# A change to a kernel

A Trainium2 kernel in Tile for eight cores. Each change is traced through the code before it is run; then its result is given, and at the end why.

## The inputs

From the reference program:

~~~python
D_MODEL = 1024
BATCH = 1
SEQ = 128
DEPTH = 2
DEC_BATCH = 1
DEC_SEQ = 512
PAST_LEN = 128
GRID_W = 64
N_MIXERS = 2
N_ATTN_LAYERS = (DEPTH + 1) // 2
N_POOL_LAYERS = DEPTH // 2
HEAD_DIM = 128
N_HEADS = D_MODEL // HEAD_DIM
N_KV_HEADS = N_HEADS // 4
QKV_DIM = (N_HEADS + 2 * N_KV_HEADS) * HEAD_DIM
ROPE_THETA = 10000.0
Q_BLOCK = 128
POOL_WINDOWS = (2, 4, 8, 16)
N_POOL_GROUPS = len(POOL_WINDOWS)
POOL_GROUP_DIM = D_MODEL // N_POOL_GROUPS
N_EXPERTS = 16
CAPACITY_FACTOR = 2
D_FF_EXPERT = D_MODEL
N_MOD = 6
EPS = 1e-6
kernel_name = "hybrid_dit_attn_pool_ecmoe_step"
_drawn_inputs = setup_float32
def setup_float32(seed: int = 0) -> dict:
    key = jax.random.key(0)
    ks = jax.random.split(key, 20)
    f32 = jnp.float32
    nrm = lambda k, shape, s: jax.random.normal(k, shape, f32) * s
    return {
        "x_prompt": nrm(ks[0], (BATCH, SEQ, D_MODEL), 1.0),
        "x_sample": nrm(ks[1], (DEC_BATCH, DEC_SEQ, D_MODEL), 1.0),
        "cache_k": nrm(ks[2], (DEC_BATCH, N_ATTN_LAYERS, PAST_LEN, N_KV_HEADS, HEAD_DIM), 1.0),
        "cache_v": nrm(ks[3], (DEC_BATCH, N_ATTN_LAYERS, PAST_LEN, N_KV_HEADS, HEAD_DIM), 1.0),
        "c": nrm(ks[4], (DEC_BATCH, D_MODEL), 1.0),
        "c_ctx": nrm(ks[5], (D_MODEL,), 1.0),
        "norm1": 1.0 + nrm(ks[6], (DEPTH, D_MODEL), 0.01),
        "norm2": 1.0 + nrm(ks[7], (DEPTH, D_MODEL), 0.01),
        "w_ada": nrm(ks[8], (DEPTH, D_MODEL, N_MOD * D_MODEL), D_MODEL ** -0.5),
        "b_ada": nrm(ks[9], (DEPTH, N_MOD * D_MODEL), 0.01),
        "w_qkv": nrm(ks[10], (N_ATTN_LAYERS, D_MODEL, QKV_DIM), D_MODEL ** -0.5),
        "q_norm": 1.0 + nrm(ks[11], (N_ATTN_LAYERS, HEAD_DIM), 0.01),
        "k_norm": 1.0 + nrm(ks[12], (N_ATTN_LAYERS, HEAD_DIM), 0.01),
        "w_o": nrm(ks[13], (N_ATTN_LAYERS, N_HEADS * HEAD_DIM, D_MODEL), (N_HEADS * HEAD_DIM) ** -0.5),
        "w_pool": nrm(ks[14], (N_POOL_LAYERS, N_POOL_GROUPS, POOL_GROUP_DIM, POOL_GROUP_DIM), POOL_GROUP_DIM ** -0.5),
        "pool_scale": 1.0 + nrm(ks[15], (N_POOL_LAYERS, D_MODEL), 0.1),
        "w_router": nrm(ks[16], (DEPTH, D_MODEL, N_EXPERTS), D_MODEL ** -0.5),
        "w_e_gate": nrm(ks[17], (DEPTH, N_EXPERTS, D_MODEL, D_FF_EXPERT), D_MODEL ** -0.5),
        "w_e_up": nrm(ks[18], (DEPTH, N_EXPERTS, D_MODEL, D_FF_EXPERT), D_MODEL ** -0.5),
        "w_e_down": nrm(ks[19], (DEPTH, N_EXPERTS, D_FF_EXPERT, D_MODEL), D_FF_EXPERT ** -0.5),
    }
def setup_float32(seed=0):
    import zlib
    import numpy as np
    out = dict(_drawn_inputs(seed))
    spreads = {}
    factors = {'norm1': 4.55, 'q_norm': 6.544, 'k_norm': 6.173, 'norm2': 7.172}
    for name, (base, spread) in spreads.items():
        noise = np.random.default_rng([zlib.crc32(name.encode()), seed]).standard_normal(out[name].shape)
        drawn = base * np.exp(spread * noise) if base else spread * noise
        out[name] = __import__('jax').numpy.asarray(drawn.astype(out[name].dtype))
    for name, factor in factors.items():
        out[name] = (out[name] * factor).astype(out[name].dtype)
    return out
def setup_inputs():
    return {k: jnp.asarray(v).astype(jnp.bfloat16) for k, v in setup_float32(0).items()}
~~~

## The kernel

This version passes the check below. Parts that the changes do not touch are left out, as marked.

~~~python
import numpy as np
import concourse.bass as bass
from concourse import mybir
F32 = mybir.dt.float32
F16 = mybir.dt.float16
BF16 = mybir.dt.bfloat16
ALU = mybir.AluOpType
ACTF = mybir.ActivationFunctionType
AX = mybir.AxisListType
ET = mybir.EngineType
G8 = [list(range(8))]
ALL = ("core_a", "core_b", "hbm")
D = 1024
NR = 112
CX = slice(0, 32)
LT = slice(32, 112)
EPS = 1e-6
NW = 7
FLY = 4
def input_shard_spec():
    return {
        "w_ada": (None, None, ALL),
        "b_ada": (None, ALL),
        "w_e_gate": (None, ALL, None, None),
        "w_e_up": (None, ALL, None, None),
        "w_e_down": (None, ALL, None, None),
    }
def row_tokens(c):
    ctx = [*range(16 * c - 8, 16 * c), *range(16 * c + 16, 16 * c + 24), *range(16 * c, 16 * c + 16)]
    lat = [*(64 * c + 4 * p + q for q in range(4) for p in range(16)), *range(64 * c - 8, 64 * c), *range(64 * c + 64, 64 * c + 72)]
    return [(1, t) for t in ctx] + [(0, t) for t in lat]
def tables():
    rope = np.zeros((8, 128, 2 * NR), np.float32)
    sel = np.zeros((8, 128, 5, NR), np.float32)
    pool = np.zeros((8, 128, 4, NR), np.float32)
    inv = 10000.0 ** (-np.arange(32, dtype=np.float64) / 32)
    for c in range(8):
        toks = row_tokens(c)
        for r, (is_ctx, t) in enumerate(toks):
            n = 128 if is_ctx else 512
            ok = 0 <= t < n
            if is_ctx:
                rope[c, :, r] = 1.0
            else:
                ar, ac = (t // 64) * inv, (t % 64) * inv
                rope[c, :, r] = np.concatenate([np.cos(ar), np.cos(ar), np.cos(ac), np.cos(ac)])
                rope[c, :, NR + r] = np.concatenate([-np.sin(ar), np.sin(ar), -np.sin(ac), np.sin(ac)])
            if ok:
                if is_ctx:
                    sel[c, t, 0, r] = 1.0
                else:
                    sel[c, t // 4, 1 + t % 4, r] = 1.0
                for g, w in enumerate((2, 4, 8, 16)):
                    lo, hi = max(t - w // 2, 0), min(t + w - w // 2, n)
                    for k, (kc, kt) in enumerate(toks):
                        if kc == is_ctx and 0 <= kt < n:
                            if lo <= kt < hi:
                                pool[c, k, g, r] += 1.0 / (hi - lo)
                            if kt == t:
                                pool[c, k, g, r] -= 1.0
    p = np.arange(128)
    iota = np.concatenate([1000 + np.arange(64), np.arange(16)]).astype(np.float32)
    core16 = np.concatenate([sel.reshape(8, 128, 5 * NR), pool.reshape(8, 128, 4 * NR), np.broadcast_to(iota, (8, 128, 80))], 2)
    ids = np.stack([4 * p + q for q in range(4)], 1)
    flat = ids.T.reshape(-1)
    ties = [np.where(flat[None, 128 * q :] < ids[:, q : q + 1], -2e-38, 0.0) for q in range(4)]
    ties.append(2e-38 * np.sign(p[None, :] - p[:, None]))
    pick = np.zeros((128, 2, 128), np.float32)
    for j in range(2):
        pick[2 * (p // 16) + j, j, p] = 1.0
    all16 = np.concatenate([*ties, pick.reshape(128, 256)], 1)
    perm = np.zeros((128, 128), np.float32)
    perm[p ^ 32, p] = 1.0
    slotv = np.stack([p % 16, *(1000 + 16 * q + p % 16 for q in range(4))], 1)
    off = np.zeros((128, 5, 2), np.float32)
    for q in range(4):
        off[:, 1 + q] = 1000 + 128 * q + (63.5 if q == 3 else 0)
    mask = np.zeros((128, 2), np.float32)
    mask[LT, 0] = 1
    mask[CX, 1] = 1
    maskt = np.zeros((128, 128), np.float32)
    maskt[0:2] = mask.T
    all32 = np.concatenate([np.eye(128), perm, slotv, off.reshape(128, 10), mask, maskt], 1)
    return core16, all16, all32, rope
def vcol(v, n, t, w):
    return v[:, 4 * n : 4 * n + 4, t : t + 1].broadcast_to([128, 4, w])
def kernel(tc, ins, outs):
    from contextlib import ExitStack
    import ml_dtypes
    nc = tc.nc
    V, A, P, T, S = nc.vector, nc.scalar, nc.gpsimd, nc.tensor, nc.sync
    core16, all16, all32, rope_np = tables()
    SYNC = mybir.DependencyInfo(mybir.DependencyClass.Sync, mybir.DependencyReason.DATA)
    pid = nc.partition_id()
    with ExitStack() as es:
        const = es.enter_context(tc.tile_pool(name="const", bufs=1))
        wpool = es.enter_context(tc.tile_pool(name="wexp", bufs=1))
        banks = ExitStack()
        psum = [es.enter_context(tc.tile_pool(name="psa", bufs=4, space=bass.MemoryType.PSUM))]
        pss = banks.enter_context(tc.tile_pool(name="pss", bufs=2, space=bass.MemoryType.PSUM))
        turn = [0]
        x = const.tile([128, 8, NR], F32, name="x")
        ea = es.enter_context(ExitStack())
        at = ea.enter_context(tc.tile_pool(name="attn", bufs=1))
        es.enter_context(tc.manual_schedule(engines={ET.PE, ET.DVE, ET.Activation, ET.Pool, ET.SP}))
        def ps(dtype=F32):
            turn[0] += 1
            return psum[turn[0] % len(psum)].tile([128, 512 if dtype == F32 else 1024], dtype, name="ps", tag="ps")
        def ps2():
            return pss.tile([128, 1024], F32, name="ps2", tag="ps2")
        flying = []
        def load(out, in_, after=None):
            i = S.dma_start(out=out, in_=in_)
            if after is not None:
                tc.add_manual_dep(i.ins, after.ins.name, SYNC, reason="exchange first")
            if len(flying) >= FLY:
                tc.add_manual_dep(i.ins, flying[-FLY].ins.name, SYNC, reason="few in flight")
            flying.append(i)
            return i
        def const_tab(name, arr, dt, npdt):
            t = const.tile(list(arr.shape), dt, name=name)
            return t, nc.inline_tensor(np.ascontiguousarray(arr.astype(npdt)), name="tab_" + name)
        craw = const.tile([128, 2, 8], BF16, name="craw")
        S.dma_start(out=craw[:, 0, :], in_=ins["c"][0].rearrange("(p k) -> p k", k=8))
        S.dma_start(out=craw[:, 1, :], in_=ins["c_ctx"][:].rearrange("(p k) -> p k", k=8))
        c32, c32d = const_tab("c32", all32, F32, np.float32)
        xb = at.tile([NR, D], BF16, name="xb")
        xs, xp = ins["x_sample"][0], ins["x_prompt"][0]
        xown = xs[bass.ds(pid * 64, 64), :].rearrange("(p q) f -> q p f", q=4)
        A.dma_start(out=xb[32:64, :], in_=xown[0:2])
        A.dma_start(out=xb[64:96, :], in_=xown[2:4])
        A.dma_start(out=xb[16:32, :], in_=xp[bass.ds(pid * 16, 16), :])
        A.dma_start(out=xb[96:104, :], in_=xs[bass.ds(((pid * 8 + 63) & 63) * 8, 8), :])
        badv = at.tile([28, 128], BF16, name="badv")
        P.dma_start(out=badv[0:12, :], in_=ins["b_ada"].rearrange("l (b p) -> (l b) p", p=128))
        P.dma_start(out=xb[0:8, :], in_=xp[bass.ds(((pid * 2 + 15) & 15) * 8, 8), :])
        P.dma_start(out=xb[8:16, :], in_=xp[bass.ds(((pid * 2 + 2) & 15) * 8, 8), :])
        P.dma_start(out=xb[104:112, :], in_=xs[bass.ds(((pid * 8 + 8) & 63) * 8, 8), :])
        A.preload_act_table_set("silu_and_others")
        wada = at.tile([128, 8, 768], BF16, name="wada", tag="wada")
        w0v = ins["w_ada"][0].rearrange("(p k) n -> p k n", k=8)
        S.dma_start(out=wada[:, 0:2, :], in_=w0v[:, 0:2, :])
        S.dma_start(out=c32[:, 0:128], in_=c32d[:, 0:128])
        for h in range(1, 4):
            S.dma_start(out=wada[:, 2 * h : 2 * h + 2, :], in_=w0v[:, 2 * h : 2 * h + 2, :])
        vecs = at.tile([64, 128], BF16, name="vecs")
        P.dma_start(out=badv[12:28, :], in_=ins["norm1"].rearrange("l (b p) -> (l b) p", p=128))
        for a, b, src in ((0, 1, ins["q_norm"]), (1, 2, ins["k_norm"]), (2, 18, ins["norm2"]), (18, 26, ins["pool_scale"])):
            P.dma_start(out=vecs[a:b, :], in_=src.rearrange("l (b p) -> (l b) p", p=128))
            if a == 1:
                P.dma_start(out=c32[:, 128:401], in_=c32d[:, 128:401])
        idf, pmat, slotv, off, mask2, maskt = (c32[:, a:b] for a, b in ((0, 128), (128, 256), (256, 261), (261, 271), (271, 273), (273, 401)))
        rope = at.tile([128, 2, NR], F32, name="rope")
        roped = nc.inline_tensor(np.ascontiguousarray(rope_np.astype(np.float32)), name="ropetab")
        P.dma_start(out=rope[:], in_=roped[bass.ds(pid, 1), :, :].squeeze(0).rearrange("p (a b) -> p a b", a=2))
        wqv = ins["w_qkv"][0].rearrange("(k p) n -> p k n", p=128)
        wkv = wpool.tile([128, 8, D], BF16, name="wkv", tag="we", bufs=NW)
        ckb = at.tile([128, 256], BF16, name="ckb")
        P.dma_start(out=ckb[:], in_=ins["cache_k"][0, 0].rearrange("t h d -> t (h d)"))
        cvb = at.tile([128, 256], BF16, name="cvb")
        P.dma_start(out=cvb[:], in_=ins["cache_v"][0, 0].rearrange("t h d -> t (h d)"))
        eps = const.tile([128, 1], F32, name="eps")
        V.memset(eps[:], EPS)
        ones = const.tile([128, 128], BF16, name="ones")
        V.memset(ones[:], 1.0)
        mhalf = const.tile([128, 1], BF16, name="mhalf")
        V.memset(mhalf[:], -0.5)
        onef = const.tile([128, 128], F32, name="onef")
        V.memset(onef[:], 1.0)
        sil = const.tile([128, 2, 8], F32, name="sil")
        A.activation(out=sil[:], in_=craw[:], func=ACTF.Silu)
        A.preload_act_table_set("natural_log_exp_and_others")
        silT = const.tile([128, 8, 4], BF16, name="silT")
        silv = sil[:].rearrange("p a k -> p k a")
        V.tensor_copy(silT[:, :, 0:2], silv)
        V.tensor_tensor(out=silT[:, :, 2:4], in0=silv, in1=silT[:, :, 0:2], op=ALU.subtract)
        idb = const.tile([128, 128], BF16, name="idb")
        V.tensor_copy(idb[:], idf)
        idh = const.tile([128, 128], F16, name="idh")
        P.tensor_copy(idh[:], idf)
        def rsqrt(out, in_, n):
            A.activation(out=out, in_=in_, func=ACTF.Ln, scale=1.0 / n, bias=eps[0 : in_.shape[0], :])
            A.activation(out=out, in_=out, func=ACTF.Exp, scale=-0.5)
# ... lines 184 to 186 left out
        ss0 = at.tile([NR, 1], F32, name="ss0")
        xnr = wpool.tile([NR, D], F32, name="xnr", tag="we", bufs=NW)
        A.activation(out=xnr[:], in_=xb[:], func=ACTF.Square, accum_out=ss0[:])
        rs0 = at.tile([NR, 1], F32, name="rs0")
        rsqrt(rs0[:], ss0[:], D)
        V.tensor_scalar(out=xnr[:], in0=xb[:], scalar1=rs0[:], scalar2=None, op0=ALU.mult)
        V.tensor_copy(x[:].rearrange("p a b -> p (a b)"), px[:, 0 : 8 * NR])
        def ada_mm(pm, ks):
            for k in ks:
                for b in range(6):
                    T.matmul(pm[:, 4 * b : 4 * b + 4], lhsT=wada[:, k, 128 * b : 128 * b + 128], rhs=silT[:, k, :], start=(k == 0 and b == 0), stop=(k == 7 and b == 5))
        def heads_psum(H, n=NR):
            return ps()[:, 0 : n * H].rearrange("p (a b) -> p a b", b=n)
        def normed_transposed(n):
            pxv = heads_psum(4)
            for k in range(4):
                T.transpose(pxv[:, k, :], xnr[:, 512 * n + 128 * k : 512 * n + 128 * k + 128], idf[0:NR, 0:NR])
            return pxv
        vec = const.tile([128, 54], F32, name="vec")
# ... lines 206 to 213 left out
        def late_vectors():
            pv = ps(BF16)
            T.transpose(pv[:, 0:26], vecs[0:26, :], idb[0:26, 0:26])
            V.tensor_copy(vec[:, 28:54], pv[:, 0:26])
            return pv
        def rope_tables():
            pg = ps()
            T.matmul(pg[:, 0:2], lhsT=pmat, rhs=vec[:, 28:30], start=True, stop=True)
            gp = at.tile([128, 2], F32, name="gp")
            V.tensor_copy(gp[:], pg[:, 0:2])
            for i in (1, 0):
                ct = at.tile([128, NR], F32, name=f"ct{i}")
                st = at.tile([128, NR], F32, name=f"st{i}")
                P.tensor_scalar(out=ct[:], in0=rope[:, 0, :], scalar1=vec[:, 28 + i : 29 + i], scalar2=None, op0=ALU.mult)
                P.tensor_scalar(out=st[:], in0=rope[:, 1, :], scalar1=gp[:, i : i + 1], scalar2=None, op0=ALU.mult)
                tabs[i] = (ct, st)
        tabs = {}
        mods, A1, A2 = [], [], []
        ada_mine = [const.tile([128, 12], F32, name=f"mine{l}") for l in range(2)]
        ada_all = [const.tile([128, 8, 12], F32, name=f"mods{l}") for l in range(2)]
        def ada_send(l, pm, cc, sem):
            pmv = pm[:, 0:24].rearrange("p (b t) -> p b t", t=4)
            mine = ada_mine[l]
            mv = mine[:].rearrange("p (b t) -> p b t", t=2)
            V.tensor_tensor(out=mv, in0=pmv[:, :, 0:2], in1=vec[:, 6 * l : 6 * l + 6].unsqueeze(2).broadcast_to([128, 6, 2]), op=ALU.add)
            i = V.tensor_tensor(out=mv, in0=pmv[:, :, 2:4], in1=mv, op=ALU.add)
            n = cc.remote_dma_broadcast_einops(ada_all[l][:], mine[:], remote_sem=sem, repeat="R p f -> S p R f")
            cc.wait_inc(sem, n, acquire=[ada_all[l][:]])
            return i
        def ada_scales(l, which):
            m = ada_all[l][:].rearrange("p r (b t) -> p (r b) t", t=2)
            if not which:
                mods.append(m)
            at_, v0 = ((8, 12), (32, 30))[which]
            a = const.tile([128, 8, 2], F32, name=f"a{at_}{l}")
            nv = vec[:, v0 + 8 * l : v0 + 8 * l + 8].unsqueeze(2).broadcast_to([128, 8, 2])
            V.scalar_tensor_tensor(out=a[:], in0=m[:, at_ : at_ + 8, :], scalar=1.0, in1=nv, op0=ALU.add, op1=ALU.mult)
            (A2 if which else A1).append(a)
        def warm(n):
            pj = ps()
            for _ in range(n):
                T.matmul(pj[:].rearrange("p (a b) -> p a b", a=4), lhsT=ones[:], rhs=ones[:].unsqueeze(1).broadcast_to([128, 4, 128]), start=True, stop=True)
        V_all = at.tile([128, 5, 256], F16, name="V_all")
        kT = at.tile([128, 8, 2, 2, 80], F16, name="kT")
        with tc.collective(replica_groups=G8, sems=4, shared_outs=[ada_all[0][:], V_all[:], kT[:], ada_all[1][:]]) as cc:
# ... lines 259 to 265 left out
            wq = wpool.tile([128, 8, D], BF16, name="wq", tag="we", bufs=NW)
            for h in range(4):
                load(wq[:, :, 256 * h : 256 * h + 256], wqv[:, :, 256 * h : 256 * h + 256])
            h1 = at.tile([128, 8, NR], F32, name="h1")
            h1T = at.tile([128, 2, 8, NR], F16, name="h1T")
# ... lines 271 to 284 left out
            def projT(pv, w, heads, ks, by_head=False):
                loops = [(i, k) for k in ks for i in range(len(heads))] if not by_head else [(i, k) for i in range(len(heads)) for k in ks]
                for i, k in loops:
                    for hl in range(2):
                        c = heads[i]
                        T.matmul(pv[:, i, :], lhsT=w[:, k, c : c + 128], rhs=h1T[:, hl, k, :], start=(k == 0 and hl == 0 and i == 0), stop=(k == 7 and hl == 1 and i == len(heads) - 1))
            def rotate_pe(pv, H, nm):
                qf = at.tile([128, H, NR], F32, name="qf" + nm, bufs=2)
                A.copy(qf[:], pv)
                prv = heads_psum(H)
                T.matmul(prv, lhsT=pmat, rhs=qf[:], start=True, stop=True)
                return qf, prv
            def rotate_mul(qf, prv, which, H, nm):
                ct, st = tabs[which]
                t1 = at.tile([128, H, NR], F32, name="t1" + nm)
                P.tensor_tensor(out=t1[:], in0=qf[:], in1=ct[:].unsqueeze(1).broadcast_to([128, H, NR]), op=ALU.mult)
                V.tensor_tensor(out=qf[:], in0=prv, in1=st[:].unsqueeze(1).broadcast_to([128, H, NR]), op=ALU.mult)
                V.tensor_tensor(out=qf[:], in0=qf[:], in1=t1[:], op=ALU.add)
            pk = heads_psum(2)
            projT(pk, wkv, [0, 128], range(8))
            kf = at.tile([128, 2, NR], F32, name="qfk")
            A.copy(kf[:], pk)
            sqk = at.tile([128, 2, NR], F32, name="sqk")
            A.activation(out=sqk[:], in_=pk, func=ACTF.Square)
            pv_ = ps()
            def vproj(ks):
                for k in ks:
                    for hl in range(2):
                        T.matmul(pv_[0:NR, 0:256], lhsT=h1T[:, hl, k, :], rhs=wkv[:, k, 256:512], start=(k == 0 and hl == 0), stop=(k == 7 and hl == 1))
# ... lines 314 to 317 left out
            rsk = at.tile([128, 2, NR], F32, name="rsk")
# ... lines 319 to 321 left out
            kTm = at.tile([128, 2, 2, 80], F16, name="kTm")
            V.tensor_copy(kTm[:, :, 0, :], kf[:, :, 16:96])
            ksent = V.tensor_tensor(out=kTm[:, :, 1, :], in0=kf[:, :, 16:96], in1=kTm[:, :, 0, :], op=ALU.subtract)
            n = cc.remote_dma_broadcast_einops(kT[:].rearrange("p r a b c -> p r (a b c)"), kTm[:].rearrange("p a b c -> p (a b c)"), remote_sem=cc.sems[2], repeat="R p f -> S p R f")
            cc.wait_inc(cc.sems[2], n, acquire=[kT[:]])
            lsc = const.tile([128, 1], F32, name="lsc")
            V.memset(lsc[:], float(np.log(128.0 ** -0.5)))
            ML = 107
            A0 = (0, 107, 213)
            qlat = at.tile([128, 2, 8, 80], F16, name="qlat")
            qctx = at.tile([128, 2, 8, 32], F16, name="qctx")
            rq = at.tile([128, 2, 4], F32, name="rq")
            qst = {}
            def q_squares(g, pq):
                sl = at.tile([128, 4, 80], F32, name="sql")
                sc = at.tile([128, 4, 32], F32, name="sqc")
                A.activation(out=sl[:], in_=pq[:, :, LT], func=ACTF.Square)
                A.activation(out=sc[:], in_=pq[:, :, CX], func=ACTF.Square)
                return sl, sc
            def q_pe(g, pq):
                qf, prv = rotate_pe(pq, 4, "q")
                sl, sc = q_squares(g, pq)
                prs = ps()
                slf = sl[:].rearrange("p a b -> p (a b)")
                for t, a in enumerate(A0):
                    T.matmul(prs[0:ML, t : t + 1], lhsT=slf[:, a : a + ML], rhs=onef[:, 0:1], start=True, stop=True)
                T.matmul(prs[:, 3:4], lhsT=sc[:].rearrange("p a b -> p (a b)"), rhs=onef[:, 0:1], start=True, stop=True)
                qst[g] = qf, prv, prs
            def q_post(g):
                qf, prv, prs = qst[g]
                rotate_mul(qf, prv, 0, 4, "q")
            def q_norms(g):
                for rows, cols in ((slice(0, ML), slice(0, 3)), (slice(0, 128), slice(3, 4))):
                    o = rq[rows, g, cols]
                    A.activation(out=o, in_=qst[g][2][rows, cols], func=ACTF.Ln, scale=1.0 / 128, bias=eps[rows, :])
                    A.activation(out=o, in_=o, func=ACTF.Exp, scale=-0.5, bias=lsc[rows, :])
            def q_split(g):
                hs = slice(4 * g, 4 * g + 4)
                qf = qst[g][0]
                A.copy(qlat[:, 0, hs, :], qf[:, :, LT])
                A.copy(qctx[:, 0, hs, :], qf[:, :, CX])
                V.tensor_tensor(out=qlat[:, 1, hs, :], in0=qf[:, :, LT], in1=qlat[:, 0, hs, :], op=ALU.subtract)
                V.tensor_tensor(out=qctx[:, 1, hs, :], in0=qf[:, :, CX], in1=qctx[:, 0, hs, :], op=ALU.subtract)
            def q_heads(g):
                return [512 * g + 128 * i for i in range(4)]
            ckT = at.tile([128, 2, 128], BF16, name="ckT")
# ... lines 368 to 380 left out
            vh = at.tile([NR, 256], F16, name="vh")
            A.copy(vh[:], pv_[0:NR, 0:256])
            n = cc.remote_dma_broadcast_einops(V_all[:], vh[16:96, :], remote_sem=cc.sems[1], repeat="R (q p) f -> S (R p) q f", sizes=dict(q=5))
            cc.wait_inc(cc.sems[1], n, acquire=[V_all[:]])
            q_norms(0)
            wrb = const.tile([128, 2, 8, 16], BF16, name="wrb")
            P.dma_start(out=wrb[:], in_=ins["w_router"].rearrange("l (k p) e -> p l k e", p=128))
            cc16 = const.tile([128, 1088], F16, name="cc16")
            c16d = nc.inline_tensor(np.ascontiguousarray(core16.astype(np.float16)), name="core16")
            P.dma_start(out=cc16[:], in_=c16d[bass.ds(pid, 1), :, :].squeeze(0))
            ca16 = const.tile([128, 1664], BF16, name="ca16")
# ... lines 392 to 397 left out
            oT = at.tile([128, 8, NR], F16, name="oT")
            PT = [at.tile([128, 5, 320], F16, name="pT", bufs=2) for _ in range(2)]
            PC = [at.tile([128, 128], F16, name="pcT", bufs=2) for _ in range(2)]
# ... lines 401 to 417 left out
            def soft_max(i):
                g, t = tiles[i]
                s = st8[i]
                M, w = (128, 128) if t == 3 else (ML, 640)
                mx = at.tile([128, 1], F32, name="mx", bufs=3)
                V.reduce_max(out=mx[0:M], in_=s[0:M, 0:w], axis=AX.X)
                nb = at.tile([128, 1], F32, name="nb", bufs=3)
                rr = rq[0:M, g, t : t + 1]
                V.scalar_tensor_tensor(out=nb[0:M], in0=mx[0:M], scalar=-1.0, in1=rr, op0=ALU.mult, op1=ALU.mult)
                st8[i] = s, nb, rr
            def soft_exp(i):
                g, t = tiles[i]
                s, nb, rr = st8[i]
                M, w = (128, 128) if t == 3 else (ML, 640)
                pe = at.tile([128, 640], F16, name="pe", bufs=3)
                sm = at.tile([128, 1], F32, name="sm", bufs=3)
                A.activation(out=pe[0:M, 0:w], in_=s[0:M, 0:w], func=ACTF.Exp, bias=nb[0:M], scale=rr, accum_out=sm[0:M])
                st8[i] = pe, sm
            RI = [at.tile([128, 448], F32, name="ri")] * 2
            pri = {}
            def transp(i):
                g, t = tiles[i]
                pe, sm = st8.pop(i)
                M, w = (128, 128) if t == 3 else (ML, 640)
                pt = ps(F16)
                ptv = pt[:, 0:640].rearrange("p (a b) -> p a b", a=5)
                for q in range(w // 128):
                    T.transpose(ptv[:, q, 0:M], pe[0:M, 128 * q : 128 * q + 128], idh[0:M, 0:M])
                return ptv
            def inverse(i, sm):
                M = 128 if tiles[i][1] == 3 else ML
                V.reciprocal(out=sm[0:M], in_=sm[0:M])
                dg = at.tile([128, 128], F32, name="dg", bufs=2)
                P.tensor_scalar(out=dg[0:M, 0:M], in0=idf[0:M, 0:M], scalar1=sm[0:M], scalar2=None, op0=ALU.mult)
                return dg
            def keep(i, ptv):
                g, t = tiles[i]
                if t == 3:
                    V.tensor_copy(PC[g][:], ptv[:, 0, :])
                else:
                    a0 = A0[t]
                    A.copy(PT[g][:, 0:3, a0 : a0 + ML], ptv[:, 0:3, 0:ML])
                    V.tensor_copy(PT[g][:, 3:5, a0 : a0 + ML], ptv[:, 3:5, 0:ML])
            def spread(i, dg):
                g, t = tiles[i]
                M = 128 if t == 3 else ML
                c0 = 320 if t == 3 else A0[t]
                if t == 0:
                    pri[g] = ps()
                T.matmul(pri[g][:, c0 : c0 + M], lhsT=onef[0:M, :], rhs=dg[0:M, 0:M], start=True, stop=True)
            def flat(g, c=slice(0, 448)):
                A.copy(RI[g][:, c], pri[g][:, c])
            def pv_mul(g):
                dsl = slice(128 * g, 128 * g + 128)
                po = ps()
                for q in range(5):
                    T.matmul(po[:, 0:320], lhsT=V_all[:, 1 + q, dsl] if q < 4 else cvb[:, dsl], rhs=PT[g][:, q, :], start=(q == 0), stop=(q == 4))
                T.matmul(po[:, 320:448], lhsT=V_all[:, 0, dsl], rhs=PC[g][:], start=True, stop=True)
                return po
            def pv_div(g, po):
                hs = slice(4 * g, 4 * g + 4)
                ri = RI[g]
                V.tensor_tensor(out=oT[:, hs, LT], in0=po[:, 0:320].rearrange("p (a b) -> p a b", a=4), in1=ri[:, 0:320].rearrange("p (a b) -> p a b", a=4), op=ALU.mult)
                V.tensor_tensor(out=oT[:, hs, CX], in0=po[:, 320:448].rearrange("p (a b) -> p a b", a=4), in1=ri[:, 320:448].rearrange("p (a b) -> p a b", a=4), op=ALU.mult)
            scores(0)
            wo = wpool.tile([128, 8, D], BF16, name="wo", tag="we", bufs=NW)
            for h in range(4):
                load(wo[:, 2 * h : 2 * h + 2, :], ins["w_o"][0].rearrange("(k p) n -> p k n", p=128)[:, 2 * h : 2 * h + 2, :], ksent if h == 0 else None)
            wada = at.tile([128, 8, 768], BF16, name="wada", tag="wada")
# ... lines 487 to 490 left out
            def load_columns(l, j, which):
                wexp[l, j, which] = wpool.tile([128, 8, D], BF16, name=f"we{l}{j}{which}", tag="we", bufs=NW)
                src = ins["w_e_" + which][l, j].rearrange("(k p) n -> p k n", p=128)
                for m in range(4):
                    cs = slice(256 * m, 256 * m + 256)
                    load(wexp[l, j, which][:, :, cs], src[:, :, cs])
            def load_expert(l, j, which, after=None, ks=range(8)):
                if (l, j, which) not in wexp:
                    wexp[l, j, which] = wpool.tile([128, 8, D], BF16, name=f"we{l}{j}{which}", tag="we", bufs=NW)
                src = ins["w_e_" + which][l, j].rearrange("(k p) n -> p k n", p=128)
                for i, h in enumerate(ks):
                    load(wexp[l, j, which][:, h, :], src[:, h, :], after if i == 0 else None)
            load_expert(0, 0, "gate")
            load_expert(0, 0, "up")
            wpl = const.tile([128, 4, 2, 256], BF16, name="wpl")
# ... lines 506 to 513 left out
            wf = const.tile([128, 8, 32], F32, name="wf")
            wr = const.tile([128, 2, 8, 16], F32, name="wr")
            knb = at.tile([128, 2, 128], BF16, name="knb")
            kvo = const.tile([128, 2, 256], BF16, name="kvo")
            def router_weights(l, step=None):
                if step in (None, 0):
                    for t in range(2):
                        P.tensor_tensor(out=wf[:, :, 16 * t : 16 * t + 16], in0=wr[:, l, :, :], in1=A2[l][:, :, t : t + 1].broadcast_to([128, 8, 16]), op=ALU.mult)
                if step in (None, 1):
                    wra.append(const.tile([128, 8, 2, 32], F16, name=f"wra{l}", tag="wra"))
                    P.tensor_copy(wra[l][:, :, 0, :], wf[:])
                if step in (None, 2):
                    P.tensor_tensor(out=wra[l][:, :, 1, :], in0=wf[:], in1=wra[l][:, :, 0, :], op=ALU.subtract)
            def router_bias(l):
# ... lines 528 to 530 left out
                bs = const.tile([2, 16], F32, name=f"bs{l}")
# ... lines 532 to 535 left out
                rb = const.tile([NR, 16], F32, name=f"rb{l}")
# ... lines 537 to 539 left out
            def residual(views, gv):
                for n in range(2):
                    b4 = slice(4 * n, 4 * n + 4)
                    for eng, r0, r1, t in ((P, 0, 32, 1), (V, 32, NR, 0)):
                        tmp = const.tile([128, 4, 32 if t else 80], F32, name=f"tmpr{t}", bufs=2)
                        V.tensor_tensor(out=tmp[:], in0=views[n][:, :, r0:r1], in1=vcol(gv, n, t, r1 - r0), op=ALU.mult)
                        eng.tensor_tensor(out=x[:, b4, r0:r1], in0=x[:, b4, r0:r1], in1=tmp[:], op=ALU.add)
                    yield n
            pwv = []
            def out_proj(n, heads):
                for h in heads:
                    for i in range(4):
                        b = 4 * n + i
                        T.matmul(pwv[n][:, i, :], lhsT=wo[:, h, 128 * b : 128 * b + 128], rhs=oT[:, h, :], start=(h == 0 and i == 0), stop=(h == 7 and i == 3))
            dgs = {}
            for i in range(8):
# ... lines 556 to 560 left out
                if i == 7:
                    banks.close()
                    psum.append(es.enter_context(tc.tile_pool(name="psb", bufs=4, space=bass.MemoryType.PSUM)))
# ... lines 564 to 612 left out
        sq = const.tile([128, 8, NR], F16, name="sq")
        def row_stats(res, router=None):
            pts = []
            pr = None if router is None else ps()
            pq = ps()
            def logits(a, n):
                for k in range(4 * n, 4 * n + 4):
                    for b in range(2 - a):
                        T.matmul(pr[0:NR, 0:32], lhsT=xsp[:, a, k, :], rhs=wra[router][:, k, b, :], start=(k == 0 and a == 0 and b == 0), stop=(k == 7 and a == 1))
            def rows(n):
                pt = ps()
                for k in range(4):
                    T.transpose(pt[0:NR, 128 * k : 128 * k + 128], x[:, 4 * n + k, :], idf)
                pts.append(pt)
            xsp = None if router is None else const.tile([128, 2, 8, NR], F16, name="xsp", tag="xsp")
            hp = None if router is not None else fp.tile([NR, D], F16, name="hh", bufs=2)
            for n in res:
                b4 = slice(4 * n, 4 * n + 4)
                if router is not None:
                    A.copy(xsp[:, 0, b4, :], x[:, b4, :])
                if n:
                    V.scalar_tensor_tensor(out=sq[:, b4, :], in0=x[:, b4, :], scalar=2.0 ** -12, in1=x[:, b4, :], op0=ALU.mult, op1=ALU.mult)
                else:
                    A.activation(out=sq[:, b4, :], in_=x[:, b4, :], func=ACTF.Square, scale=2.0 ** -6)
                if router is None:
                    warm(1 + n)
                if router is None:
                    rows(n)
                    (V.tensor_copy if n else A.copy)(hp[:, 512 * n : 512 * n + 512], pts[n][0:NR, :])
                for k in range(4 * n, 4 * n + 4):
                    T.matmul(pq[0:NR, 0:1], lhsT=sq[:, k, :], rhs=ones[:, 0:1], start=(k == 0), stop=(k == 7))
                if router is not None:
                    logits(0, n)
            rs = const.tile([NR, 1], F32, name="rs", bufs=2)
            rsqrt(rs[:], pq[0:NR, 0:1], D / 4096)
            if router is None:
                warm(2)
                return hp, rs
            for n in range(2):
                b4 = slice(4 * n, 4 * n + 4)
                (V if n else P).tensor_tensor(out=xsp[:, 1, b4, :], in0=x[:, b4, :], in1=xsp[:, 0, b4, :], op=ALU.subtract)
                logits(1, n)
            for n in range(2):
                rows(n)
            return pts, rs, pr
        def normed_rows(fp, pts, rs, pr):
            hh = fp.tile([NR, D], F16, name="hh", bufs=2)
            A.activation(out=hh[:, 0:512], in_=pts[0][0:NR, :], func=ACTF.Copy, scale=rs[:])
            i = V.tensor_scalar(out=hh[:, 512:1024], in0=pts[1][0:NR, :], scalar1=rs[:], scalar2=None, op0=ALU.mult)
            return hh, i
# ... lines 663 to 667 left out
        P.dma_start(out=outs[2].rearrange("a b t h d -> (a b t) (h d)"), in_=kvo[:, 0, :])
        P.dma_start(out=outs[3].rearrange("a b t h d -> (a b t) (h d)"), in_=kvo[:, 1, :])
        ea.close()
        fp = es.enter_context(tc.tile_pool(name="ffn", bufs=1))
        def ffn(l, pt_rs, extra):
            h_all = fp.tile([128, 5, D], F16, name="h_all")
            ac = fp.tile([128, 5, 2], F32, name="ac")
            rk_all = fp.tile([128, 5, 8, 2], F16, name="rk_all")
            ya = [fp.tile([128, 5, D], F16, name=f"ya{j}") for j in range(2)]
            with tc.collective(replica_groups=G8, sems=8, shared_outs=[h_all[:], ac[:], rk_all[:], ya[0][:], ya[1][:]]) as cc:
                pts, rs, pr = pt_rs
                lg = fp.tile([NR, 16], F32, name="lg")
                for r, c in ((slice(32, 64), 0), (slice(64, 112), 0), (CX, 16)):
                    V.scalar_tensor_tensor(out=lg[r, :], in0=pr[r, c : c + 16], scalar=rs[r, :], in1=rbias[l][r, :], op0=ALU.mult, op1=ALU.add)
                rm = fp.tile([NR, 1], F32, name="rm")
                V.reduce_max(out=rm[:], in_=lg[:], axis=AX.X, negate=True)
                aff = fp.tile([NR, 16], F32, name="aff")
                rsum = fp.tile([NR, 1], F32, name="rsum")
# ... lines 686 to 688 left out
                n = cc.remote_dma_broadcast_einops(ac[:], aff[16:96, :], remote_sem=cc.sems[0], rearrange="R (q p) (S j) -> S (R p) q j", sizes=dict(q=5, j=2))
                cc.wait_inc(cc.sems[0], n, acquire=[ac[:]])
                hh, hsent = normed_rows(fp, *pt_rs)
                A.preload_act_table_set("silu_and_others")
                n = cc.remote_dma_broadcast_einops(h_all[:], hh[16:96, :], remote_sem=cc.sems[1], repeat="R (q p) f -> S (R p) q f", sizes=dict(q=5))
                cc.wait_inc(cc.sems[1], n, acquire=[h_all[:]])
                if l == 1:
                    load_expert(1, 1, "gate", hsent)
# ... lines 697 to 714 left out
                df = fp.tile([128, 4, 128], F32, name="df")
                sg4 = fp.tile([128, 4, 128], BF16, name="sg4")
# ... lines 717 to 722 left out
                r1 = fp.tile([128, 5, 2], F32, name="r1")
                V.memset(r1[:, 4, :], 0.0)
                cmp = [fp.tile([128, 1152], BF16, name="cmp", bufs=2) for _ in range(2)]
# ... lines 726 to 742 left out
                rk = fp.tile([128, 5, 2], F16, name="rk")
# ... lines 744 to 746 left out
                sx = fp.tile([128, 2, 16], F16, name="sctx")
                V.tensor_tensor(out=sx[:], in0=iotac.unsqueeze(1).broadcast_to([128, 2, 16]), in1=rk[:, 0, :].unsqueeze(2).broadcast_to([128, 2, 16]), op=ALU.is_equal)
                s1 = fp.tile([128, 4, 2, 64], F16, name="slat")
                V.tensor_tensor(out=s1[:].rearrange("p a b c -> p (a b) c"), in0=iotal.unsqueeze(1).broadcast_to([128, 8, 64]), in1=rk[:, 1:5, :].rearrange("p a b -> p (a b)").unsqueeze(2).broadcast_to([128, 8, 64]), op=ALU.is_equal)
                n = cc.remote_dma_broadcast_einops(rk_all[:], rk[:], remote_sem=cc.sems[2], repeat="R p q j -> S p q R j")
                cc.wait_inc(cc.sems[2], n, acquire=[rk_all[:]])
                xeT = fp.tile([128, 8, 2, 80], F16, name="xeT")
                sh2 = mods[l][:, 24:32, :]
# ... lines 755 to 759 left out
                for n in range(2):
                    pg = ps()
                    for b in range(4):
                        c0 = 512 * n + 128 * b
                        for q in range(4):
                            T.matmul(pg[:, 128 * b : 128 * b + 128], lhsT=h_all[:, 1 + q, c0 : c0 + 128], rhs=s1[:, q, :, :].rearrange("p a b -> p (a b)"), start=(q == 0), stop=(q == 3))
                    pgl.append(pg)
                tx = fp.tile([128, 8, 2, 16], F32, name="tx")
                tl = [fp.tile([128, 2, 2, 64], F32, name=f"tl{n}") for n in range(2)]
                V.tensor_tensor(out=tx[:].rearrange("p b j s -> p b (j s)"), in0=pgx[:, 0:256].rearrange("p (b c) -> p b c", b=8), in1=A2[l][:, :, 1:2].broadcast_to([128, 8, 32]), op=ALU.mult)
                V.tensor_tensor(out=xeT[:, :, :, 0:16], in0=tx[:], in1=sh2[:, :, 1:2].unsqueeze(3).broadcast_to([128, 8, 2, 16]), op=ALU.add)
                for n in range(2):
                    b0 = 4 * n
                    V.tensor_tensor(out=tl[n][:].rearrange("p b j s -> p b (j s)"), in0=pgl[n][:, 0:256].rearrange("p (b c) -> p b c", b=2), in1=A2[l][:, b0 : b0 + 2, 0:1].broadcast_to([128, 2, 128]), op=ALU.mult)
                    V.tensor_tensor(out=xeT[:, b0 : b0 + 2, :, 16:80], in0=tl[n][:], in1=sh2[:, b0 : b0 + 2, 0:1].unsqueeze(3).broadcast_to([128, 2, 2, 64]), op=ALU.add)
                    for b in range(2, 4):
                        A.activation(out=xeT[:, b0 + b, :, 16:80], in_=pgl[n][:, 128 * b : 128 * b + 128].rearrange("p (j s) -> p j s", j=2), func=ACTF.Identity, scale=A2[l][:, b0 + b, 0:1], bias=sh2[:, b0 + b, 0:1])
                lo, hi = (16, 96) if l else (0, NR)
                nr = hi - lo
                W = [fp.tile([128, 5, nr], F16, name=f"W{j}") for j in range(2)]
                ra = fp.tile([16, 2, nr], F16, name="ra")
                def token_ranks():
                    p = ps()
                    for q in range(5):
                        T.matmul(p[0:16, 0:nr], lhsT=rk_all[:, q, :, :].rearrange("p a b -> p (a b)"), rhs=sel[:, q, lo:hi], start=(q == 0), stop=(q == 4))
                    T.transpose(p[0:16, 128 : 128 + NR], aff[:], idf[0:NR, 0:NR])
                    A.copy(ra[:, 0, :], p[0:16, 0:nr])
                    A.activation(out=ra[:, 1, :], in_=p[0:16, 128 + lo : 128 + hi], func=ACTF.Copy, scale=16.0)
                def combine_weights():
                    pb = ps()
                    for j in range(2):
                        T.matmul(pb[:, 2 * nr * j : 2 * nr * (j + 1)], lhsT=pick[0:16, j, :], rhs=ra[:].rearrange("p a b -> p (a b)"), start=True, stop=True)
                    wb = fp.tile([128, 2, 2, nr], F32, name="wb")
                    A.copy(wb[:].rearrange("p j a b -> p (j a b)"), pb[:, 0 : 4 * nr])
                    yield
                    for j in range(2):
                        for q in range(5):
                            V.scalar_tensor_tensor(out=W[j][:, q, :], in0=wb[:, j, 0, :], scalar=slotv[:, q : q + 1], in1=wb[:, j, 1, :], op0=ALU.is_equal, op1=ALU.mult)
                        yield
                act = [fp.tile([128, 8, 80], F16, name="act", bufs=2) for _ in range(2)]
                def hidden(j, n, kparts, between=None):
                    pa, pu = ps(), ps()
                    for ks in kparts:
                        for p, which in ((pa, "gate"), (pu, "up")):
                            if p is pu and between:
                                between()
                            w = wexp[l, j, which]
                            for i in range(4):
                                f = slice(128 * (4 * n + i), 128 * (4 * n + i) + 128)
                                for k in ks:
                                    one = len(kparts) == 1
                                    T.matmul(p[:, 80 * i : 80 * i + 80], lhsT=w[:, k, f], rhs=xeT[:, k, j, :], start=(k == 0 and (one or i == 0)), stop=(k == 7 and (one or i == 3)))
                    sg = fp.tile([128, 320], F32, name="sg", bufs=2)
                    A.activation(out=sg[:], in_=pa[:, 0:320], func=ACTF.Silu)
                    V.scalar_tensor_tensor(out=act[j][:, 4 * n : 4 * n + 4, :].rearrange("p a b -> p (a b)"), in0=sg[:], scalar=1.0 / 16, in1=pu[:, 0:320], op0=ALU.mult, op1=ALU.mult)
                def down_cols():
                    wd = wexp[l, 0, "down"]
                    yt = fp.tile([128, 8, 80], F16, name="sg", bufs=2)
                    for n in range(2):
                        py = ps()[:, 0:320].rearrange("p (a b) -> p a b", a=4)
                        for k in range(8):
                            for i in range(4):
                                b = 4 * n + i
                                T.matmul(py[:, i, :], lhsT=wd[:, k, 128 * b : 128 * b + 128], rhs=act[0][:, k, :], start=(k == 0 and i == 0), stop=(k == 7 and i == 3))
                        V.tensor_tensor(out=yt[:, 4 * n : 4 * n + 4, :], in0=py, in1=g2c[l][:, 4 * n : 4 * n + 4, :], op=ALU.mult)
                    return yt
                def send_cols(yt):
                    ye = fp.tile([80, D], F16, name="ye", bufs=2)
                    pt = ps(F16)
                    for b in range(8):
                        T.transpose(pt[0:80, 128 * b : 128 * b + 128], yt[:, b, :], idh[:])
                    got = A.copy(ye[:], pt[0:80, :])
                    if l == 0:
                        load_expert(1, 0, "gate", got, range(4, 8))
                    nn = cc.remote_dma_broadcast_einops(ya[0][:], ye[:], remote_sem=cc.sems[3], repeat="R (q p) f -> S (R p) q f", sizes=dict(q=5))
                    cc.wait_inc(cc.sems[3], nn, acquire=[ya[0][:]])
                def down_rows():
                    wd = wexp[l, 1, "down"]
                    ye = fp.tile([80, D], F16, name="ye", bufs=2)
                    for n in range(2):
                        pys = [ps(), ps()]
                        for ks in (range(4), range(4, 8)) if n == 0 and l == 0 else (range(8),):
                            for i in range(2):
                                c0 = 512 * n + 256 * i
                                for k in ks:
                                    T.matmul(pys[i][0:80, 0:256], lhsT=act[1][:, k, :], rhs=wd[:, k, c0 : c0 + 256], start=(k == 0), stop=(k == 7))
                        for i in range(2):
                            m = 2 * n + i
                            cs = slice(256 * m, 256 * m + 256)
                            last = V.tensor_tensor(out=ye[:, cs], in0=pys[i][0:80, 0:256], in1=g2r[l][:, cs], op=ALU.mult)
                            nn = cc.remote_dma_broadcast_einops(ya[1][:, :, cs], ye[:, cs], remote_sem=cc.sems[4 + m], repeat="R (q p) f -> S (R p) q f", sizes=dict(q=5))
                            cc.wait_inc(cc.sems[4 + m], nn, acquire=[ya[1][:, :, cs]])
                    return last
                K8 = [range(8)]
                gate_cols(l)
# ... lines 855 to 869 left out
                down_rows()
                pzv = [heads_psum(4, nr) for n in range(2)]
                for j in range(2):
                    for n in range(2):
                        for i in range(4):
                            b = 4 * n + i
                            for q in range(5):
                                c = T.matmul(pzv[n][:, i, :], lhsT=ya[j][:, q, 128 * b : 128 * b + 128], rhs=W[j][:, q, :], start=(j == 0 and q == 0 and i == 0), stop=(j == 1 and q == 4 and i == 3))
                        if n == 0:
                            last = c
                    if j == 0:
                        continue
                    if l == 0:
                        load_expert(1, 0, "up", last)
                        warm(2)
                return add_halves(pzv, lo, hi)
        def add_halves(views, lo, hi):
            for n in range(2):
                b4 = slice(4 * n, 4 * n + 4)
                V.tensor_tensor(out=x[:, b4, lo:hi], in0=x[:, b4, lo:hi], in1=views[n], op=ALU.add)
                yield n
        g2r, g2c = {}, {}
        def gate_cols(l):
            g2c[l] = fp.tile([128, 8, 80], F16, name="df")
            for c, t, w in ((slice(0, 16), 1, 16), (slice(16, 80), 0, 64)):
                P.tensor_copy(g2c[l][:, :, c], mods[l][:, 40:48, t : t + 1].broadcast_to([128, 8, w]))
        def gate_rows(l):
            g2r[l] = const.tile([80, D], F16, name="g2r", tag="xsp")
            pt = ps(F16)
            for b in range(8):
                T.transpose(pt[0:80, 128 * b : 128 * b + 128], g2c[l][:, b, :], idh[:])
            A.copy(g2r[l][:], pt[0:80, :])
        g1p = const.tile([128, 8, 2], F32, name="g1p")
        def extra0():
            load_expert(1, 0, "gate", None, range(4))
            ada_scales(1, 0)
            ada_scales(1, 1)
            router_weights(1)
            P.tensor_tensor(out=g1p[:], in0=mods[1][:, 16:24, :], in1=vec[:, 46:54].unsqueeze(2).broadcast_to([128, 8, 2]), op=ALU.mult)
            yield
            bias = router_bias(1)
            next(bias)
            yield
            next(bias)
            yield
        def extra1():
            for _ in range(3):
                yield
        res = ffn(0, pt_rs, extra0())
        load_expert(1, 0, "down")
        hp, rs = row_stats(res)
        pms = fp.tile([NR, 4, NR], F16, name="pms")
        V.tensor_scalar(out=pms[:], in0=poolm[0:NR], scalar1=rs[:], scalar2=None, op0=ALU.mult)
        dT = fp.tile([128, 8, NR], F16, name="dT")
# ... lines 924 to 935 left out
                for k in range(2):
                    T.matmul(ppv[n][:, i, :], lhsT=wpl[:, g, k, 128 * m : 128 * m + 128], rhs=dT[:, 2 * g + k, :], start=(k == 0), stop=(k == 1))
        warm(4)
        pt_rs = row_stats(residual(ppv, g1p[:]), 1)
        res = ffn(1, pt_rs, extra1())
        xo = fp.tile([80, D], BF16, name="hh", bufs=2)
        fin = fp.tile([128, 5, D], BF16, name="h_all")
        lat_o = outs[1][0].rearrange("(c q) f -> c q f", q=4)
        with tc.collective(replica_groups=G8, sems=2, shared_outs=[fin[:]]) as cc:
            for n in res:
                cs = slice(512 * n, 512 * n + 512)
                pt = ps()
                for k in range(4):
                    T.transpose(pt[0:80, 128 * k : 128 * k + 128], x[:, 4 * n + k, 16:96], idf)
                A.copy(xo[:, cs], pt[0:80, :])
                nn = cc.remote_dma_broadcast_einops(fin[:, :, cs], xo[:, cs], remote_sem=cc.sems[n], repeat="R (q p) f -> S (R p) q f", sizes=dict(q=5))
                cc.wait_inc(cc.sems[n], nn, acquire=[fin[:, :, cs]])
            for n in range(2):
                cs = slice(512 * n, 512 * n + 512)
                A.dma_start(out=outs[0][0][:, cs], in_=fin[:, 0, cs])
                S.dma_start(out=lat_o[:, :, cs], in_=fin[:, 1:5, cs])
~~~

## The check

Each version is built for the chip and then run in the instruction-level simulator with its race detector on. The run must end, and the outputs must be finite and agree with the reference within bounds. A version can fail by a data race, a semaphore race, a deadlock, NaN or inf, wrong values, a read of memory that it has not written, or a refusal by the build. The simulator fills memory that was never written with NaN and refuses most reads of bytes that still belong to an earlier tile. Tile gives a tile its slot at its first write; tiles of one tag take their slots in the order in which the code first writes them, while other ready work may be reordered; a deadlock over slots is found when the kernel is built. The race detector takes semaphore waits and drains, with what follows from them, as order. Queue order serves between TensorE's matmuls and transposes, except in the row-tile case below; on another engine it does not order a compute instruction's write after an earlier compute instruction's read, whatever the distance. It also counts as data races, when nothing orders them, two engines on one PSUM bank and 32-partition quadrant, reads included; two matmuls from different row tiles of one tiling mode into one bank and quadrant; and two Pool instructions in which different Q7 cores both read or both write the same 16 partitions, the cores being counted from each operand's start partition. A wait on an engine's compute instruction covers its earlier compute instructions. Most reads of SBUF or PSUM bytes last written under another tensor's name are refused, padding included.

## Change 1, to the kernel above

~~~diff
--- before.py
+++ after.py
@@ -87,6 +87,7 @@
 def kernel(tc, ins, outs):
     from contextlib import ExitStack
     import ml_dtypes
+    from concourse.libnrt import CoreAddress, get_dma_mask_from_physical, logical_to_physical_core_id
     nc = tc.nc
     V, A, P, T, S = nc.vector, nc.scalar, nc.gpsimd, nc.tensor, nc.sync
     core16, all16, all32, rope_np = tables()
@@ -830,7 +831,7 @@
                         T.transpose(pt[0:80, 128 * b : 128 * b + 128], yt[:, b, :], idh[:])
                     got = A.copy(ye[:], pt[0:80, :])
                     if l == 0:
-                        load_expert(1, 0, "gate", got, range(4, 8))
+                        load_expert(1, 0, "gate", got, range(4, 7))
                     nn = cc.remote_dma_broadcast_einops(ya[0][:], ye[:], remote_sem=cc.sems[3], repeat="R (q p) f -> S (R p) q f", sizes=dict(q=5))
                     cc.wait_inc(cc.sems[3], nn, acquire=[ya[0][:]])
                 def down_rows():
@@ -880,14 +881,22 @@
                     if j == 0:
                         continue
                     if l == 0:
-                        load_expert(1, 0, "up", last)
+                        load_expert(1, 0, "gate", last, range(7, 8))
+                        load_expert(1, 0, "up")
                         warm(2)
-                return add_halves(pzv, lo, hi)
+                return add_final(pzv) if l else add_halves(pzv, lo, hi)
         def add_halves(views, lo, hi):
             for n in range(2):
                 b4 = slice(4 * n, 4 * n + 4)
                 V.tensor_tensor(out=x[:, b4, lo:hi], in0=x[:, b4, lo:hi], in1=views[n], op=ALU.add)
                 yield n
+        def add_final(views):
+            xf = const.tile([128, 8, 80], F32, name="xf", tag="xsp")
+            for n in range(2):
+                b4 = slice(4 * n, 4 * n + 4)
+                V.tensor_tensor(out=xf[:, b4, 0:64].rearrange("f b (p q) -> f b p q", q=4), in0=x[:, b4, 32:96].rearrange("f b (q p) -> f b p q", q=4), in1=views[n][:, :, 16:80].rearrange("f b (q p) -> f b p q", q=4), op=ALU.add)
+                V.tensor_tensor(out=xf[:, b4, 64:80], in0=x[:, b4, 16:32], in1=views[n][:, :, 0:16], op=ALU.add)
+                yield n, xf
         g2r, g2c = {}, {}
         def gate_cols(l):
             g2c[l] = fp.tile([128, 8, 80], F16, name="df")
@@ -939,18 +948,26 @@
         pt_rs = row_stats(residual(ppv, g1p[:]), 1)
         res = ffn(1, pt_rs, extra1())
         xo = fp.tile([80, D], BF16, name="hh", bufs=2)
-        fin = fp.tile([128, 5, D], BF16, name="h_all")
-        lat_o = outs[1][0].rearrange("(c q) f -> c q f", q=4)
+        fin = wpool.tile([80, 8, D], BF16, name="fin", tag="we", bufs=NW)
         with tc.collective(replica_groups=G8, sems=2, shared_outs=[fin[:]]) as cc:
-            for n in res:
-                cs = slice(512 * n, 512 * n + 512)
+            for n, xf in res:
                 pt = ps()
                 for k in range(4):
-                    T.transpose(pt[0:80, 128 * k : 128 * k + 128], x[:, 4 * n + k, 16:96], idf)
-                A.copy(xo[:, cs], pt[0:80, :])
-                nn = cc.remote_dma_broadcast_einops(fin[:, :, cs], xo[:, cs], remote_sem=cc.sems[n], repeat="R (q p) f -> S (R p) q f", sizes=dict(q=5))
-                cc.wait_inc(cc.sems[n], nn, acquire=[fin[:, :, cs]])
+                    c = slice(128 * k, 128 * k + 128)
+                    T.transpose(pt[0:80, c], xf[:, 4 * n + k, :], idf)
+                A.copy(xo[:, 512 * n : 512 * n + 512], pt[0:80, :])
+            for arm in tc.SwitchCoreId([ET.Pool], n=128):
+                rank = arm.logical % 8
+                phys = [logical_to_physical_core_id(arm.logical - rank + r) for r in range(8)]
+                masks = [get_dma_mask_from_physical(q, phys[0]) for q in phys]
+                to = CoreAddress.from_physical(phys[0])
+                for n in range(2):
+                    cs = slice(512 * n, 512 * n + 512)
+                    cc.remote_dma(fin[:, rank, cs], xo[:, cs], remote_sem=cc.sems[n], pid=to.pnc, routing_id=to.rid, dma_engine_mask=masks[rank])
+                if rank == 0:
+                    for n in range(2):
+                        cc.wait_inc(cc.sems[n], sum(m.bit_count() for m in masks), acquire=[fin[:, :, 512 * n : 512 * n + 512]])
             for n in range(2):
                 cs = slice(512 * n, 512 * n + 512)
-                A.dma_start(out=outs[0][0][:, cs], in_=fin[:, 0, cs])
-                S.dma_start(out=lat_o[:, :, cs], in_=fin[:, 1:5, cs])
+                A.dma_start(out=outs[0][0].rearrange("(c p) f -> p c f", c=8)[:, :, cs], in_=fin[64:80, :, cs])
+                S.dma_start(out=outs[1][0].rearrange("(c p) f -> p c f", c=8)[:, :, cs], in_=fin[0:64, :, cs])
~~~

### Trace

1. The hunks, in order.
- An import of address helpers.
- `send_cols`: the layer-0 load of expert (1,0) "gate" shrinks to blocks 4 to 6.
- End of `ffn`: "gate" block 7 is loaded after `last`, then "up" without `after`; layer 1 returns `add_final`.
- `add_final`: new tile `xf` `[128, 8, 80]` F32 in const tag `xsp`; writes tokens in natural order.
- Tail: `fin` becomes `[80, 8, D]` BF16 in `wexp` tag `we`. The broadcast and its two waits go. A 128-arm Pool switch sends each core's `xo` to rank 0, and only rank 0 waits. The two output DMAs per half stay outside the switch, with new views.

2. Weight loads. Is any block of (1,0) "gate" missed? `extra0` loads `range(4)`, `send_cols` loads 4, 5 and 6, and the tail of `ffn(0)` loads 7. The key `(l, j, which)` already exists, so the third call reuses the tile. All eight blocks are written once. "up" is first written after "gate", as before in program order. Losing `after` on "up" removes only an explicit edge; its slot is still taken through Tile's release. SP runs "gate" block 7 first, which itself depends on `last`, a matmul that precedes it on TensorE. No cycle follows from the printed lines.

3. `xf` space and slot. It needs 8·80·4 = 2560 bytes per partition. The tag's largest tile is `xsp`, 2·8·112·2 = 3584 bytes, so the slot does not grow. The earlier tile in layer 1 is `g2r`, last read by the multiply in `down_rows`, which is issued before the generator is consumed. Tile orders the reuse, and nothing waits in a circle.

4. `add_final` operands. With `lo = 16`, `nr = 80`, `views[n]` is `[128, 4, 80]`; columns 0..15 are rows 16..31 and 16..79 are rows 32..95. For the latents, `x[:, b4, 32:96]` as `(q p)` has p up to 16 and index 16q+p. `row_tokens` gives that row token 64c+4p+q, and `xf` writes index 4p+q. First case q=0, p=0 gives 0; middle q=2, p=5 reads 37 and writes 22; last q=3, p=15 reads 63 and writes 63. Context goes to 64..79. The result is a correct permutation.
Is the shape legal? Each operand has at most three free dimensions, as does the existing `xeT[:, b0 : b0 + 2, :, 16:80]` add; `x` and `xf` are in SBUF and only `views[n]` is in PSUM, so the one-PSUM-tensor limit in the Trainium skill's PSUM page holds.

5. Transposes. `xf[:, 4*n+k, :]` is `[128, 80]`, F32, with F32 identity into `pt[0:80, c]`; k = 0..3 fills 512 columns, one bank. Columns and rows are all written before `A.copy`. `xo` is `[80, 1024]`, filled in halves at n=0 and n=1. Both halves are written before the switch reads them.

6. Slot of `fin`. It takes 8·1024·2 = 16384 bytes, exactly the `we` size. With `NW = 7`, layer 1 uses six expert tiles at most: gate, up and down for j = 0 and 1. A seventh slot, or one released from them, is available, so slot exhaustion closes. The chosen slot has carried bf16 weights earlier in the kernel, on every core.

7. Semaphores. Each core, for n = 0 and 1, sends with `masks[rank]` and `remote_sem=cc.sems[n]` to `phys[0]`. Rank 0 waits for `sum(m.bit_count() for m in masks)` on each. If each sender adds one per engine in its mask, the total matches all eight senders. The two halves have separate semaphores, so neither wait can be filled by the other half. The exact increment of `remote_dma` is in builder code that is not printed; no mismatch can be shown.

8. Output addressing on rank 0. `fin[:, rank, cs]` receives 80 partitions. `fin[64:80, :, cs]` to `"(c p) f -> p c f"` with c=8 gives p=16, token 16c+p. `fin[0:64, :, cs]` gives p=64, token 64c+p. First, middle and last: c=0 p=0 is 0, c=4 p=10 is 266, c=7 p=63 is 511. These are right, and the DMA steps partitions in dim 0 only. On rank 0, `acquire` on Pool precedes the reads on the ACT and SP queues.

9. Who writes `fin` on ranks 1 to 7? The only write to it is `cc.remote_dma(fin[:, rank, cs], ..., pid=to.pnc, routing_id=to.rid)`, and `to = CoreAddress.from_physical(phys[0])`. Every sender aims at rank 0's SBUF. In the old version `remote_dma_broadcast_einops` with `S` put the data on every core, and each core waited. Now cores 1..7 receive nothing.

10. Do those cores read it? `A.dma_start(out=outs[0][0]..., in_=fin[64:80, :, cs])` and `S.dma_start(..., in_=fin[0:64, :, cs])` stand after the arm loop, inside the collective but under no rank test. All eight cores run them. On core 1, n=0, the ACT queue reads partitions 64..79, columns 0..511 of each of eight blocks; those bytes were last written as an expert or projection weight in the `we` slot, under another name. Such a read is refused. Were the slot somehow fresh, its bytes would hold the NaN fill.

11. Could something close it? `shared_outs=[fin[:]]` names the tile as a remote destination; no printed line writes its bytes on ranks 1..7. `wait_inc(..., acquire=...)` stands under `if rank == 0`, and even there it only waits. Whether the check compares only rank 0's outputs is not shown, but the refusal occurs at the read, before any comparison.

12. Weighing. The load split, `xf`, the permutation, the slot count and rank 0's path close on printed lines. The `remote_dma` count and the handling of `fin` inside the arms rest on unseen builder code. The remaining fault is met on every schedule: cores 1 to 7 read a `fin` that no core has written in their SBUF, in a slot still carrying weights. The forecast is a refused read of another tile's bytes; a pass remains possible if entry to the collective claims those bytes and only rank 0's outputs are compared.

Verdict before the run: it reads memory that it has not written, or goes out of bounds (chance of passing: 33 in 100).

### Result

The version read memory that it had not written, or went out of bounds.

~~~text
concourse.bass_interp.WorkerFailure: Worker process crashed during simulation: 2 (exit code 1), 3 (exit code 1), 4 (exit code 1), 6 (exit code 1), 7 (exit code 1), 8 (exit code 1)
Worker 2 raised RuntimeError: Attempt to read data for sbuf tensor fin_2726 (id: 233) accessed memory that's potentially conflicting with
- we01down_1120 (line 500, id: 146)
(The other workers' errors are in this exception's `raised`, and on stderr.)
~~~

## Trying a fix

Step 10 found this. Worker 2 is such a core: `fin_2726` (id 233) is the read tile, and id 146, `we01down_1120`, allocated at line 500, is the slot's last writer. The repair must write `fin` on every core before the entry handshake; one memset keeps rank 0's gather intact.

~~~diff
--- before.py
+++ after.py
@@ -950,4 +950,5 @@
         xo = fp.tile([80, D], BF16, name="hh", bufs=2)
         fin = wpool.tile([80, 8, D], BF16, name="fin", tag="we", bufs=NW)
+        P.memset(fin[:], 0.0)
         with tc.collective(replica_groups=G8, sems=2, shared_outs=[fin[:]]) as cc:
             for n, xf in res:
~~~

The memset gives all 80 partitions and 16384 bytes to `fin` on each core, so ranks 1 to 7 read defined zeros, and rank 0's pieces overwrite them after the entry handshake. No slot is added. The risks are a check that compares the other ranks' outputs, a handshake that does not order the memset before the peers' writes, and a `remote_dma` count that the first fault hid. A pass is somewhat more likely than not. Chance of passing: 66 in 100.

The patched version passed the check.

The patched version passed (not run on a chip), so the zeros suffice for the check, and the memset's order before the peers' writes held. It only quiets the check: ranks 1 to 7 now store zeros. "The repair must write `fin` on every core" is false: putting the output DMAs under the rank test would also remove those reads. The memset adds Pool work before the collective.

## Why change 1 failed

The deciding rule is the check's own: most reads of SBUF or PSUM bytes last written under another tensor's name are refused. Before the change, `remote_dma_broadcast_einops` filled `fin` on every core. On a chip the unpatched read would, by the code, return old weights with no error. Those stores are useless either way, so only the checker objects, provided those cores' outputs do not count. The printed code does not show that, but the patched version passed while those cores stored zeros, which bears it out for this check.

The trace in hindsight. The forecast was right, by the right cause. Steps 9 and 10 decided it.

Steps 7, 8 and 11 misread `wait_inc`. Step 7, "Rank 0 waits for", step 8, "`acquire` on Pool precedes the reads", and step 11, "even there it only waits", are false: by default the call executes nothing, on Pool or elsewhere, and the later reads of `fin` wait for the count. Those reads stand after the join, so they wait for the largest count over the arms, and the join makes that count up on ranks 1 to 7, whose arms announce none. Step 1's "only rank 0 waits" is false for the same reason: only rank 0's arm announces counts, but the reads wait on every core.

The result settles step 11's doubt: naming `fin` in `shared_outs` does not claim its bytes. Step 7's increment per engine remained a guess about unseen builder code, but the patched version passed with the count as written.

To carry over. When a broadcast to every core is replaced by sends to one rank, check each later read of the destination that the other ranks can still run, and find who wrote those bytes on the cores that no longer receive them.
